# A change to a kernel

A Trainium2 kernel in raw Bass for eight cores. Each change is traced through the code before it is run; then its result is given, and at the end why.

## The inputs

From the reference program:

~~~python
D_MODEL = 1024
BATCH = 1
SEQ = 1024
DEPTH = 1
HG_HEADS = 4
HG_DK = 128
HG_DV = 128
HG_W = HG_HEADS * HG_DK
HG_VW = HG_HEADS * HG_DV
HG_CHUNK = 64
SB_HEADS = 8
SB_DH = 64
SB_W = SB_HEADS * SB_DH
DA_HEADS = 4
DA_DH = 64
DA_DV = 2 * DA_DH
DA_QK = DA_HEADS * 2 * DA_DH
DA_W = DA_HEADS * DA_DV
REL_BUCKETS = 32
REL_MAX_DIST = 128
D_FF = 2816
CONV_W = 3
Q_BLOCK = 128
N_BRANCH = 3
RMS_EPS = 1e-6
IN_SPLITS = (HG_W, HG_W, HG_VW, HG_VW,
             SB_W, SB_W, SB_W,
             DA_QK, DA_QK, DA_W,
             N_BRANCH * D_MODEL)
IN_WIDTH = sum(IN_SPLITS)
kernel_name = 'hybrid_hgrn2_stickbreak_diffattn_block'
_drawn_inputs = setup_inputs
def setup_inputs(seed: int = 0) -> dict:
    key = jax.random.key(seed)
    ks = jax.random.split(key, 18)
    def nrm(k, shape, scale):
        return jax.random.normal(k, shape, jnp.float32) * scale
    ff2 = 2 * D_FF
    return {
        'x': nrm(ks[0], (BATCH, SEQ, D_MODEL), 1.0),
        'attn_norm_w': 1.0 + nrm(ks[1], (DEPTH, D_MODEL), 0.05),
        'w_in': nrm(ks[2], (DEPTH, D_MODEL, IN_WIDTH), D_MODEL ** -0.5),
        'hgrn_lower_bounds': nrm(ks[3], (DEPTH, HG_W), 0.5),
        'hgrn_onorm_w': 1.0 + nrm(ks[4], (DEPTH, HG_DV), 0.05),
        'w_hgrn_out': nrm(ks[5], (DEPTH, HG_VW, D_MODEL), HG_VW ** -0.5),
        'w_sb_out': nrm(ks[6], (DEPTH, SB_W, D_MODEL), SB_W ** -0.5),
        'diff_lambda': nrm(ks[7], (DEPTH, 4, DA_DH), 0.1),
        'diff_onorm_w': 1.0 + nrm(ks[8], (DEPTH, DA_DV), 0.05),
        'w_diff_out': nrm(ks[9], (DEPTH, DA_W, D_MODEL), DA_W ** -0.5),
        'rel_bias': nrm(ks[10], (REL_BUCKETS, DA_HEADS), 0.5),
        'w_out': nrm(ks[11], (DEPTH, D_MODEL, D_MODEL), D_MODEL ** -0.5),
        'ffn_norm_w': 1.0 + nrm(ks[12], (DEPTH, D_MODEL), 0.05),
        'w_up': nrm(ks[13], (DEPTH, D_MODEL, ff2), D_MODEL ** -0.5),
        'conv_w': nrm(ks[14], (DEPTH, CONV_W, ff2), CONV_W ** -0.5),
        'conv_b': nrm(ks[15], (DEPTH, ff2), 0.01),
        'w_down': nrm(ks[16], (DEPTH, D_FF, D_MODEL), D_FF ** -0.5),
        'final_norm_w': 1.0 + nrm(ks[17], (D_MODEL,), 0.05),
    }
def setup_inputs(seed=0):
    import zlib
    import numpy as np
    out = dict(_drawn_inputs(seed))
    spreads = {}
    factors = {'hgrn_onorm_w': 3.697, 'conv_b': 8.0, 'diff_onorm_w': 3.813, 'ffn_norm_w': 3.15}
    for name, (base, spread) in spreads.items():
        noise = np.random.default_rng([zlib.crc32(name.encode()), seed]).standard_normal(out[name].shape)
        drawn = base * np.exp(spread * noise) if base else spread * noise
        out[name] = __import__('jax').numpy.asarray(drawn.astype(out[name].dtype))
    for name, factor in factors.items():
        out[name] = (out[name] * factor).astype(out[name].dtype)
    return out
~~~

## The kernel

This version passes the check below. Parts that the changes do not touch are left out, as marked.

~~~python
from contextlib import ExitStack
import math
import numpy as np
import concourse.bass as bass
from concourse import mybir
F32 = mybir.dt.float32
F32R = mybir.dt.float32r
I32 = mybir.dt.int32
ALU = mybir.AluOpType
ACT = mybir.ActivationFunctionType
AX = mybir.AxisListType
CORES = 8
P = 128
S = 1024
D = 1024
KT = D // P
HALF = 512
NT = S // P
HALO = 2
NQ = P + HALO
OWN = slice(HALO, NQ)
HEADS = 4
DH = 64
# ... lines 24 to 26 left out
FT = 2816 // P
DOWN_LAG = 3
EPS = 1e-6
# ... lines 30 to 32 left out
QK_SCALE = DH ** -0.5
# ... lines 34 to 36 left out
EXP_LN = "natural_log_exp_and_others"
CHUNK = P
CHUNKS = S // CHUNK
# ... lines 40 to 48 stand in the diff
ROW = ASC + DESC
HG, SB, DA = range(3)
LEFT, RIGHT, BOTH = range(3)
W_IN = {"hq": 0, "hf": 4, "hv": 8, "hg": 12, "sq": 16, "sk": 20, "sv": 24, "dq": 28, "dk": 32, "dv": 36, "gate": 40}
SLOTS, LATE_SLOTS = 4, 3
RAW_SLOTS, W_RAW, K_RAW, V_RAW, A_RAW = 9, 8, 8, 1, 4
BANKS = 4
# ... lines 56 to 64 left out
def make_units():
# ... lines 66 to 73 left out
    for kind, args in mlp_sequence():
        units.append(("up", args[0] + FT * args[1]) if kind == "up" else ("down", args[0]))
    return units
UNITS = make_units()
AT = {u: n for n, u in enumerate(UNITS)}
def own_after(q):
# ... lines 80 to 92 stand in the diff
def value_cols(half):
    return slice(0, 4 * P) if half == BOTH else slice(2 * P * half, 2 * P * (half + 1))
def make_groups():
    groups = []
    add = lambda kind, args, unit, parts=KT: groups.append((kind, args, AT[unit], parts))
    values = lambda b, w: [add("V", (b, half, i), ("in", W_IN[w] + 2 * (half == RIGHT))) for half, i in value_order(b)]
# ... lines 99 to 105 stand in the diff
        for h in range(2):
            add("F", (u, h), col("hf", u))
    values(SB, "sv")
    for u in range(4):
        if u == 0:
            add("Q", (SB, u), col("sq", u))
        add("K", (SB, u, 0), col("sk", u))
# ... lines 113 to 132 left out
GROUPS = make_groups()
GROUP_AT = {(kind, args): g for g, (kind, args, _, _) in enumerate(GROUPS)}
def last_unit(g, part):
# ... lines 136 to 142 stand in the diff
        return 1 if args[-1] == 1 and part == parts - 1 else 0
    if kind == "y":
        return 1 if args[1] % 2 == 1 and part == parts - 1 else 0
    return 1 if part == parts - 1 else 0
def used_events():
    at = {AT["down", f]: ("down_ps", f + 1) for f in range(FT)}
    for g, (_, _, unit, parts) in enumerate(GROUPS):
        for i in range(last_unit(g, parts - 1)):
# ... lines 151 to 154 left out
def is_split(n):
    kind, *args = UNITS[n]
    parts = ("hv", "hf", "sv", "sk", "dv", "dk")
# ... lines 158 to 160 left out
LATE = SPLIT_OF[AT["down", 0]]
def before(i):
    size, first = (SLOTS, 0) if i < LATE else (LATE_SLOTS, LATE)
# ... lines 164 to 173 left out
def make_order():
    order = []
    state = {"split": 0, "used": 0, "part": 0, "hi": 0}
    waiting, consumed = [], set()
    def parts_of(*names, together=1):
        out = []
        for first in range(0, len(names), together):
            block = names[first:first + together]
            counts = [1 if name[0] == "down" else GROUPS[GROUP_AT[name]][3] for name in block]
            for part, name in [(part, name) for part in range(counts[0]) for name in block]:
                down, parts = name[0] == "down", counts[0]
                g = None if down else GROUP_AT[name]
                steps = [("down",) + name[1] if down else ("mm", g, part)]
                state["part"] += KT if down else 1
                unit, count = (AT["down", name[1][0]], 1) if down else (GROUPS[g][2], last_unit(g, part))
# ... lines 189 to 191 left out
                at = state["split"]
                if state["part"] - state["hi"] >= HI_GAP and at < len(SPLITS):
                    if state["used"] > (AT["branch", DA, KT // 2 - 1] if before(at) is None else before(at)):
                        steps.append(("hi", at))
                        waiting.append((state["part"] + (LO_LAG if at >= LATE else 0), at))
                        state["split"] += 1
                        state["hi"] = state["part"]
                while waiting and waiting[0][0] <= state["part"]:
                    steps.append(("lo", waiting.pop(0)[1]))
                if part == parts - 1 and not down:
                    steps.insert(1 if name[0] == "out" else len(steps), ("evac", g))
                out.append(steps)
        return out
    def run(parts, between=()):
        between = list(between)
        for n, steps in enumerate(parts):
            while between and between[0][0] <= n:
# ... lines 209 to 260 stand in the diff
    order.append(("hg_gate",))
    run(parts_of(("F", (0, 0)), ("F", (0, 1))))
    for u in range(1, HEADS):
        run(parts_of(("F", (u, 0)), ("F", (u, 1))),
# ... lines 265 to 316 left out
SIG_TILES = ((0, 2 * KT), (2 * KT, 3 * KT))
NZ, NE, NS, NW = 5, 2, 3, 3
C_SLOTS = 4
# ... lines 320 to 322 left out
def make_places():
    step_at = {}
    for at, step in enumerate(ORDER):
        step_at[step] = at
    group_end = {}
    for g, (_, _, unit, parts) in enumerate(GROUPS):
        for i in range(last_unit(g, parts - 1)):
# ... lines 330 to 336 stand in the diff
    for count, at in ((RAW_SLOTS, lambda i: 0),
                      (W_RAW, lambda i: group_end[SPLITS[LATE - SLOTS + i // 2]]),
                      (K_RAW, lambda i: step_at["da_logits", HEADS - 1, 1]),
                      (V_RAW, lambda i: step_at["da_pv", HEADS - 1]),
                      (A_RAW, lambda i: step_at["evac", GROUP_AT["y", (DA, KT - 1)]])):
        for i in range(count):
            free.append((at(i), slot))
            slot += 1
    places, issue, last = [], [], 0
# ... lines 346 to 352 stand in the diff
    return places, issue
PLACES, ISSUED_AT = make_places()
def product(eng, out, a_hi, a_lo, b_hi, b_lo, start, stop):
    eng.matmul(out, a_hi, b_hi, start=start, stop=False, skip_group_check=True)
    eng.matmul(out, a_hi, b_lo, start=False, stop=False, skip_group_check=True)
    return eng.matmul(out, a_lo, b_hi, start=False, stop=stop, skip_group_check=True)
def f32(ap):
    return ap.bitcast(F32)
def at_least(eng, sem, value):
    if value > 0:
        eng.wait_ge(sem, value)
class Sems(dict):
    def __init__(self, nc, names):
# ... lines 366 to 372 stand in the diff
qe_e qe_ok inter_ps intra_ps o_ok
fin_sq fin_ss fin_ln fin_r fin_rg fin_o
mask_ok z_ok zc_ok cap_ok e_ok l_ok sp_ok sp_hi sp_lo tri_ok rest_ok sarg_ok w_ok w_hi w_lo pv_ok so_hi
# ... lines 376 to 380 left out
def program(nc, dram, out):
    with ExitStack() as outer:
# ... lines 383 to 386 left out
        def sb(ctx, name, shape, dt=F32):
            return ctx.enter_context(nc.sbuf_tensor(name, shape, dt))
# ... lines 389 to 396 left out
        ones = sb(stay, "ones", [P, P])
        small = sb(stay, "small", [P, 64])
        normw = small[:, 0:2 * KT].rearrange("p (n k) -> p n k", n=2)
        eps, hg_onorm, da_onorm, neg_lam = (small[:, 2 * KT + i:2 * KT + 1 + i] for i in range(4))
        sel = small[:, 2 * KT + 4:2 * KT + 6]
        lam2 = small[:, 30:32]
# ... lines 403 to 409 stand in the diff
        tmp = sb(stay, "tmp", [P, 4, NQ])
        def filler(ctx, name, columns):
            sb(ctx, name, [P, columns])
        region_a, region_b = ExitStack(), ExitStack()
        hT = sb(region_a, "hT", [P, KT, 2, S], F32R)
        with ExitStack() as plain:
            v_plain = sb(plain, "v_plain", [P, NT, 2, 4 * P])
        v = sb(region_b, "v", [P, NT, 2, 4 * P], F32R)
# ... lines 418 to 424 stand in the diff
        with ExitStack() as hg:
            hge = sb(hg, "hg_e", [P, S])
            logf = sb(hg, "hg_logf", [P, S])
# ... lines 428 to 457 left out
        bias = sb(region_a, "da_bias", [P, 2, S])
# ... lines 459 to 497 left out
        bank = lambda b: ps[b // 2][:, (b % 2) * HALF:(b % 2 + 1) * HALF]
        T0, T1 = ps[2], ps[3]
        keys = lambda u: (k01, k23)[u // 2][:, u % 2]
# ... lines 501 to 507 stand in the diff
        xslot = lambda l: (hge[:, 0:HALF], hge[:, HALF:S], logf[:, 0:HALF])[l % 3]
        kq = logf[:, HALF:S]
        flat = lambda ap: ap.rearrange("p c t -> p (c t)")
        def ring(i, part):
            return W[:, i % SLOTS, part] if i < LATE else W_late[:, (i - LATE) % LATE_SLOTS, part]
        def raw_of(n):
            slot = PLACES[n]
            for tiles, count in ((raw, RAW_SLOTS), (raw_w, W_RAW), (raw_k, K_RAW), (raw_v, V_RAW), (raw_a, A_RAW)):
                if slot < count:
                    return tiles[:, slot]
                slot -= count
        def x_of(q):
            return xr[X_SLOT[q]][:]
        def x_loaded(eng, q):
            eng.wait_ge(x_in[X_SLOT[q]], 16 if q < X_SLOTS else 32)
# ... lines 523 to 527 left out
        def out_wait(eng, g):
            count = sum(is_plain(n) == is_plain(g) for n in range(g + 1))
            eng.wait_ge(s["values_out" if is_plain(g) else "evacuated"], count)
# ... lines 531 to 542 left out
        def fin_tiles(b):
            if b == HG:
                return hg_o, tmp[:, 0:HEADS], by_head(logf[:, 0:HEADS * NQ])
            return da_o[:], by_head(lg[:, 0, 0:HEADS * NQ]), by_head(lg[:, 1, 0:HEADS * NQ])
        @block.sync
        def _(sp):
# ... lines 549 to 556 stand in the diff
                earlier = [m for m in range(n) if PLACES[m] == slot]
                if earlier:
# ... lines 559 to 565 stand in the diff
                    used_wait(sp, SPLITS[LATE - SLOTS + (slot - RAW_SLOTS) // 2])
                elif slot >= RAW_SLOTS + W_RAW + K_RAW + V_RAW:
                    sp.wait_ge(s["m_sum"], 2 * KT)
                elif slot >= RAW_SLOTS + W_RAW + K_RAW:
                    sp.wait_ge(s["da_pv"], HEADS)
                elif slot >= RAW_SLOTS:
                    sp.wait_ge(s["lg_ps"], 1 + 2 * HEADS)
                if n >= IN_FLIGHT:
                    raw_loaded(sp, n - IN_FLIGHT)
                sp.dma_start(raw_of(n), dram["weights"][n]).then_inc(raw_in[n % IN_FLIGHT], 16)
            def load_bias(u):
                if u >= 2:
                    sp.wait_ge(s["lg_ok"], 1 + 4 * (u - 1))
                src = bias_rows[u, 2:2 + PAST]
                src = bass.AP(src.tensor, src.offset, [[1, P], [1, PAST]])
                sp.dma_start(bias[:, u % 2, P:S], src).then_inc(s[f"head_in{u % 2}"], 16)
# ... lines 582 to 590 stand in the diff
                             (ident[:], dram["ident"])):
                sp.dma_start(dst, src).then_inc(s["rows_in"], 16)
            loaded = SLOTS
            for at, step in enumerate(ORDER):
                kind = step[0]
                if kind == "norm" and step[1] in X_SLOT[X_SLOTS:]:
                    load_x(X_SLOT.index(step[1], X_SLOTS))
                elif kind == "rows":
                    sp.wait_ge(s["row_ok"], 3)
                    sp.dma_start(bias_rows, rowmask[:]).then_inc(s["rows_out"], 16)
                elif kind == "hg_gate":
                    sp.wait_ge(s["rows_out"], 16)
                    sp.wait_ge(s["hT_lo"], CHUNKS)
                    sp.dma_start(levels[:], dram["hg_levels"]).then_inc(s["levels_in"], 16)
                elif kind == "sb_setup":
                    sp.wait_ge(s["fin_o"], 1)
                    sp.dma_start(mask_raw[:], dram["sb_masks"]).then_inc(s["sb_const_in"], 16)
                elif kind == "da_load":
                    sp.wait_ge(s["done"], past_k)
# ... lines 610 to 710 left out
        def _(act):
            act.preload_act_table_set(EXP_LN)
            def split_hi(n):
                if hi_by(n) == "act":
                    make_hi(act, n)
                    act.activation(ring(n, 0), raw_of(SPLITS[n]), ACT.Copy).then_inc(s["hi_act"], 1)
            def evacuate(g):
                kind, args = GROUPS[g][:2]
                ps_g = bank(g % BANKS)
                if kind == "V":
                    b, half, i = args
                    act.wait_ge(s["done"], g + 1)
                    if b == SB and (half, i) in ((LEFT, 0), (BOTH, 2)):
                        act.wait_ge(s["state_ps"], 2 if half == LEFT else HEADS)
                    if b == DA and i == 0:
                        act.wait_ge(s["pv_ok"], 2 * NT if half == LEFT else HEADS * NT)
                    cols = value_cols(half)
# ... lines 728 to 736 stand in the diff
                        act.activation(v[:, i, 0, cols], ps_g, ACT.Copy).then_inc(s["v_hi"], 1)
                elif kind == "K":
                    b, u, h = args
                    act.wait_ge(s["done"], g + 1)
                    if b == SB:
                        act.wait_ge(s["fin_o"], 1)
                        at_least(act, s["z_ok"], NT * (u - 1))
# ... lines 744 to 747 left out
                    act.activation(slot[:, 0, cols], ps_g, ACT.Copy).then_inc(s["v_hi"], 1)
                elif kind == "F":
# ... lines 750 to 752 left out
                    act.wait_ge(s["done"], g + 1)
                    at_least(act, s["turned"], u)
                    act.activation(hge[:, cols], ps_g, ACT.Abs).then_inc(s["abs_ok"], 1)
                    act.wait_ge(s["abs_ok"], n + 1)
                    act.activation(hge[:, cols], hge[:, cols], ACT.Exp, scale=-1.0).then_inc(s["exp_ok"], 1)
# ... lines 758 to 766 left out
                elif kind == "Q" and args[0] == SB:
# ... lines 768 to 772 left out
                    for h in range(2):
                        rows, cols = slice(DH * h, DH * (h + 1)), slice(NQ * h, NQ * (h + 1))
                        act.activation(q_bd[rows, u % 2, 0, cols], ps_g[rows, 0:NQ], ACT.Copy,
                                       scale=QK_SCALE).then_inc(s["q_hi"], 1)
                elif kind == "Q" and args[0] == DA:
# ... lines 778 to 781 left out
                    for h in range(2):
                        rows = slice(DH * h, DH * (h + 1))
                        act.activation(hq[rows, u, 0, 8 * h + u:8 * h + u + 5:4], ps_g[rows, 0:HALO], ACT.Copy,
                                       scale=QK_SCALE).then_inc(s["q_hi"], 1)
# ... lines 786 to 791 left out
            def up(n):
                if n < 2 * FT:
# ... lines 794 to 798 left out
                    act.activation(c[:, f % C_SLOTS, i], bank(g % BANKS)[:, OWN], ACT.Identity, bias=taps[:, 3:4],
                                   scale=taps[:, 2:3]).then_inc(s["c0_ok"], 1)
# ... lines 801 to 808 left out
            def finish(b, part):
# ... lines 810 to 826 left out
                for i in range(2):
                    act.activation(r[:, 2 * i:2 * i + 2], bank(4 + i)[:, 0:2 * NQ].rearrange("p (h q) -> p h q", h=2), ACT.Ln,
                                   bias=eps, scale=1.0 / P).then_inc(s["fin_ln"], 1)
                act.wait_ge(s["fin_ln"], 2 * n)
                act.activation(r, r, ACT.Exp, scale=-0.5).then_inc(s["fin_r"], 1)
            def stick(k):
# ... lines 833 to 841 left out
                if k < K:
                    act.wait_ge(s["cap_ok"], k + 1)
                    act.activation(e[:, k % NE], e[:, k % NE], ACT.Exp).then_inc(s["e_ok"], 1)
                    act.wait_ge(s["e_ok"], k + 1)
                    act.activation(e[:, k % NE], e[:, k % NE], ACT.Ln, bias=1.0).then_inc(s["l_ok"], 1)
                i = k - PV
                if i >= 0 and i % NT == NT - 1:
                    u = i // NT
                    act.wait_ge(s["pv_ok"], i + 1)
                    for h in range(2):
                        rows, cols = slice(DH * h, DH * (h + 1)), slice(NQ * h, NQ * (h + 1))
                        act.activation(oT[SB][rows, u], bank(7)[rows, cols], ACT.Copy).then_inc(s["so_hi"], 1)
            for step in ORDER:
# ... lines 855 to 861 left out
                elif kind == "sq":
                    q = args[0]
                    x_loaded(act, q)
# ... lines 865 to 875 stand in the diff
                elif kind == "own":
                    act.wait_ge(s["y_ok"], normed(1))
                    for i in range(HALO):
                        act.activation(h_own[:, :, 1 - i:2 - i], xr[1][:, :, i:i + 1], ACT.Copy).then_inc(s["own_ok"], 1)
                elif kind == "rows":
                    act.wait_ge(s["lam_step"], 2)
                    act.activation(lam2, lam2, ACT.Exp).then_inc(s["lam_step"], 1)
                elif kind == "root":
# ... lines 884 to 894 stand in the diff
                    act.wait_ge(s["y_ok"], normed(q))
                    act.activation(hT[:, :, 0, CHUNK * q:CHUNK * (q + 1)], x_of(q), ACT.Copy).then_inc(s["hT_hi"], 1)
                elif kind == "hg_gate":
                    act.wait_ge(s["rows_out"], 16)
                    act.wait_ge(s["hT_lo"], CHUNKS)
                    out_wait(act, g_of("G", HG, 3))
# ... lines 901 to 951 left out
                elif kind == "sig":
                    first, end = SIG_TILES[args[0]]
# ... lines 954 to 980 left out
        def _(dve):
# ... lines 982 to 986 left out
            def evacuate(g):
                kind, args = GROUPS[g][:2]
                ps_g = bank(g % BANKS)
                if is_plain(g):
                    return
                if kind == "V" or kind == "K":
                    dve.wait_ge(s["v_hi"], HI_GROUPS.index(g) + 1)
                    if kind == "V":
                        b, half, i = args
# ... lines 996 to 1182 left out
            for step in ORDER:
# ... lines 1184 to 1194 left out
                    dve.tensor_tensor(squares[:, 0:4], squares[:, 0:4], squares[:, 4:8], ALU.add).then_inc(s["sq_half"], 1)
# ... lines 1196 to 1198 left out
                elif kind == "xw":
                    q = args[0]
                    x_q = x_of(q)
                    dve.wait_ge(s["sq_ok"], q + 1)
                    if q == 0:
                        dve.wait_ge(s["const_in"], 16)
                    dve.tensor_tensor(x_q, x_q, small[:, 0:KT].rearrange("p (k o) -> p k o", o=1).to_broadcast([P, KT, CHUNK]),
                                      ALU.mult).then_inc(s["xw_ok"], 1)
                elif kind == "rows":
# ... lines 1208 to 1217 left out
                    dve.wait_ge(s["lam_step"], 3)
                    dve.tensor_tensor(neg_lam, lam2[:, 1:2], lam2[:, 0:1], ALU.subtract).then_inc(s["lam_step"], 1)
                    dve.wait_ge(s["lam_step"], 4)
# ... lines 1221 to 1231 stand in the diff
                    q = args[0]
                    cols = slice(CHUNK * q, CHUNK * (q + 1))
                    dve.wait_ge(s["hT_hi"], normed(q))
                    dve.tensor_tensor(hT[:, :, 1, cols], x_of(q), f32(hT[:, :, 0, cols]),
                                      ALU.subtract).then_inc(s["hT_lo"], 1)
# ... lines 1237 to 1243 left out
                elif kind == "hg_diag":
                    dve.wait_ge(s["hg_x"], HEADS)
                    out_wait(dve, g_of("Q", HG, HEADS - 1))
# ... lines 1247 to 1305 left out
                elif kind == "norm3":
                    dve.wait_ge(s["final_in"], 16)
                    for half in range(2):
                        cols = slice(HALF * half, HALF * (half + 1))
                        dve.wait_ge(s["sq3_ok"], half + 1)
# ... lines 1311 to 1313 left out
                    dve.tensor_scalar(y3[:, 0:HALF], y3[:, 0:HALF], r3, None, ALU.mult).then_inc(s["y3_dve"], 1)
        @block.tensor
        def _(pe):
# ... lines 1317 to 1328 stand in the diff
                first, last = part == 0, part == parts - 1
                ps_g = bank(g % BANKS)
# ... lines 1331 to 1344 stand in the diff
                    if b == HG and first:
                        pe.wait_ge(s["hT_lo"], normed(i))
                    rows = slice(P * i, P * (i + 1))
                    slot = SPLIT_OF[n] % SLOTS
                    tiles = 4 if half == BOTH else 2
                    w_hi, w_lo = (W[:, slot:slot + tiles, w, part] for w in range(2))
                    mm = product(pe, ps_g[:, 0:tiles * P], hT[:, part, 0, rows], hT[:, part, 1, rows], w_hi, w_lo, first, last)
# ... lines 1352 to 1355 left out
                elif kind in ("Q", "G", "gate"):
                    if first:
                        pe.wait_ge(s["own_ok"], 3)
# ... lines 1359 to 1378 left out
            def down(f):
                n, last = AT["down", f], f == FT - 1
# ... lines 1381 to 1392 left out
            def stick(k):
# ... lines 1394 to 1428 left out
                if i >= 0:
                    u, j = divmod(i, NT)
                    pe.wait_ge(s["w_lo"], i + 1)
                    if j == 0:
                        at_least(pe, s["so_hi"], 2 * u)
                        out_wait(pe, g_of("V", SB, *((BOTH, NT - 1) if u < 2 else (RIGHT, 1))))
# ... lines 1435 to 1438 left out
            for step in ORDER:
                kind, args = step[0], step[1:]
                if kind == "mm":
                    part_of(*args)
# ... lines 1443 to 1459 stand in the diff
                elif kind == "rows":
                    pe.wait_ge(s["rows_in"], 64)
                    pe.wait_ge(s["ln_ok"], CHUNKS)
# ... lines 1463 to 1466 left out
                elif kind == "hg_turn":
                    u = args[0]
                    if u == 0:
                        pe.wait_ge(s["row_ok"], 3)
                        pe.wait_ge(s["ln_ok"], CHUNKS)
                    pe.wait_ge(s["tiny_ok"], 2 * u + 2)
                    at_least(pe, s["krow_ok"], u)
                    pe.matmul(bank(7)[0:1, 0:P], k128[:, u:u + 1], ident[:], start=True, stop=True,
                              skip_group_check=True).then_inc(s["krow_ps"], 1)
                    pe.wait_ge(s["hg_x"], u + 1)
                    at_least(pe, s["xT_ok"], u)
                    for i in range(1, NT):
                        mm = pe.transpose(T0[:, P * (i - 1):P * i], hge[:, P * i:P * (i + 1)], ident[:])
                    mm.then_inc(s["turned"], 1)
                elif kind == "hg_state":
# ... lines 1482 to 1488 stand in the diff
                        pe.matmul(bank(6)[:, 0:P], xT[:, i - 1], v_plain[:, i, 0, cols], start=i == 1, stop=i == NT - 1,
                                  skip_group_check=True)
                    pe.wait_ge(s["krow_ok"], u + 1)
                    pe.matmul(bank(6)[:, P:2 * P], krow[:], v_plain[0:1, 1, 0, cols], start=True, stop=True,
                              skip_group_check=True).then_inc(s["state_ps"], 1)
                elif kind == "hg_halo":
                    u = args[0]
                    pe.wait_ge(s["s128_ok"], u + 1)
                    if u == 0:
                        out_wait(pe, g_of("Q", HG, HEADS - 1))
                    at = 2 * P + 2 * u
                    pe.matmul(bank(7)[:, at:at + 1], S129[:], q_halo[:, u, 0:1], start=True, stop=True, skip_group_check=True)
                    pe.matmul(bank(7)[:, at + 1:at + 2], S128[:, u], q_halo[:, u, 1:2], start=True, stop=True,
                              skip_group_check=True).then_inc(s["halo_ps"], 1)
                elif kind == "hg_diag_mm":
                    pe.wait_ge(s["kq_ok"], 1)
                    pe.wait_ge(s["xT_ok"], HEADS)
                    pe.matmul(bank(4), ones[:], kq, start=True, stop=True).then_inc(s["step_ps"], 1)
                elif kind == "hg_mm":
# ... lines 1508 to 1513 left out
                    for u in range(HEADS):
                        mm = pe.matmul(bank(4 + (l + 1) % 2)[:, P * u:P * (u + 1)], x[:, u], x[:, u], start=True, stop=True,
                                       skip_group_check=True)
                    mm.then_inc(s["step_ps"], 1)
                elif kind == "hg_inter_mm":
                    pe.wait_ge(s["qe_ok"], 1)
                    pe.wait_ge(s["s128_ok"], HEADS)
                    for u in range(HEADS):
                        mm = pe.matmul(bank(6)[:, P * u:P * (u + 1)], S128[:, u], by_head(kq)[:, u], start=True, stop=True,
                                       skip_group_check=True)
# ... lines 1524 to 1560 left out
                elif kind == "da_logits":
# ... lines 1562 to 1564 left out
                    for q_part, k_part in ((0, 0), (0, 1), (1, 0)):
                        for i in range(2):
                            rows = slice(DH * i, DH * (i + 1))
# ... lines 1568 to 1604 left out
    own = (key >= query).astype(np.float32)
# ... lines 1606 to 1611 left out
    sb = np.concatenate([eye, own, 1 - own, past, 1 - past, neg.reshape(P, -1)], axis=1).astype(np.float32)
# ... lines 1613 to 1645 left out
    small = np.concatenate([norms.reshape(P, 2 * KT), np.full((P, 1), EPS, np.float32), a["hgrn_onorm_w"].T, a["diff_onorm_w"].T,
                            np.zeros((P, 1), np.float32), const.pop("sel")], axis=1)
# ... lines 1648 to 1656 left out
    for core in range(CORES):
        first = P * core
        earlier = x[:first][::-1]
        rows = np.concatenate([x[first:first + P], earlier, np.zeros((PAST - first, D), x.dtype)])
        own = np.concatenate([rows[P:P + HALO][::-1], rows[:P]])
# ... lines 1662 to 1672 left out
    own = [r.results[core]["out0"] for core in range(CORES)]
    return np.ascontiguousarray(np.concatenate(own))[None]
~~~

## The check

Each version is built for the chip and then run in the instruction-level simulator with its race detector on. The run must end, and the outputs must be finite and agree with the reference within bounds. A version can fail by a data race, a semaphore race, a deadlock, NaN or inf, wrong values, a read of memory that it has not written, or a refusal by the build. The simulator fills memory that was never written with NaN and refuses most reads of bytes that still belong to an earlier tile. The race detector takes semaphore waits and drains, with what follows from them, as order. Queue order serves between TensorE's matmuls and transposes, except in the row-tile case below; on another engine it does not order a compute instruction's write after an earlier compute instruction's read, whatever the distance. It also counts as data races, when nothing orders them, two engines on one PSUM bank and 32-partition quadrant, reads included; two matmuls from different row tiles of one tiling mode into one bank and quadrant; and two Pool instructions in which different Q7 cores both read or both write the same 16 partitions, the cores being counted from each operand's start partition. A wait on an engine's compute instruction covers its earlier compute instructions. Most reads of SBUF or PSUM bytes last written under another tensor's name are refused, padding included.

## Change 1, to the kernel above

~~~diff
--- before.py
+++ after.py
@@ -40,9 +40,10 @@
 X_SLOTS = 5
 PARTIAL = 2
 ROWS_AT = 6
-OWN_FIRST, OWN_BETWEEN = 3, 4
-X_SLOT = (0, 1, 2, 3, 4, 1, 0, 2)
-NORMS = (1, 2, 3, 0, 4, 5, 6, 7)
+RAW_CHUNKS = 2
+OWN_FIRST, OWN_BETWEEN = 4, 3
+X_SLOT = (0, 1, 2, 3, 4, 2, 3, 0)
+NORMS = (2, 3, 0, 4, 1, 5, 6, 7)
 PAST = S - P
 ASC = S + 1
 DESC = 2 * P - 1
@@ -80,13 +81,11 @@
     units = [(kind, u) for kind in "QG" for u in range(4)]
     at = q - OWN_FIRST
     return units[at:at + 1] if 0 <= at < OWN_BETWEEN else units[OWN_BETWEEN:] if q == CHUNKS - 1 else []
-def rooted(q):
-    return (2, 1)[q] if q < 2 else q + 1
 def normed(q):
     return NORMS.index(q) + 1
 def value_order(b):
     if b == HG:
-        return [(half, i) for i in range(NT) for half in ((BOTH,) if 0 < i < NT - 1 else (LEFT, RIGHT))]
+        return [(half, i) for i in range(NT) for half in ((LEFT, RIGHT) if i < RAW_CHUNKS else (BOTH,))]
     if b == DA:
         return [(half, i) for half in (LEFT, RIGHT) for i in range(NT)]
     return [(LEFT, i) for i in range(2)] + [(BOTH, i) for i in range(2, NT)] + [(RIGHT, i) for i in range(2)]
@@ -99,7 +98,7 @@
     col = lambda w, u: ("in", W_IN[w] + u)
     for q in range(CHUNKS):
         for half in [half for half, i in value_order(HG) if i == q]:
-            add("V", (HG, half, q), ("in", W_IN["hv"] + 2 * (half == RIGHT)), KT if q else 2 * KT)
+            add("V", (HG, half, q), ("in", W_IN["hv"] + 2 * (half == RIGHT)), KT if q >= RAW_CHUNKS else 2 * KT)
         for kind, u in own_after(q):
             add(kind, (HG, u), col("hq" if kind == "Q" else "hg", u))
     for u in range(4):
@@ -136,7 +135,7 @@
     kind, args, unit, parts = GROUPS[g]
     if kind == "V":
         b, half, i = args
-        ends = {(HG, LEFT, NT - 1): 2, (HG, RIGHT, NT - 1): 2, (SB, BOTH, NT - 1): 2, (SB, RIGHT, 1): 2, (DA, LEFT, NT - 1): 2,
+        ends = {(HG, BOTH, NT - 1): 4, (SB, BOTH, NT - 1): 2, (SB, RIGHT, 1): 2, (DA, LEFT, NT - 1): 2,
                 (DA, RIGHT, NT - 1): 2}
         return ends.get(args, 0) if part == parts - 1 else 0
     if kind in ("F", "K"):
@@ -209,52 +208,44 @@
                 order.append(between.pop(0)[1])
             order.extend(steps)
         order.extend(step for _, step in between)
-    def run_chunk(blocks, first=(), middle=(), second=()):
-        if len(blocks) == 2:
-            run(blocks[0], first)
-            order.extend(middle)
-            run(blocks[1], second)
-        else:
-            run(blocks[0], [(at // 2, step) for at, step in first] + [(KT // 2, step) for step in middle]
-                + [(KT // 2 + at // 2, step) for at, step in second])
     def wide(steps):
         return [(at if at <= 16 else 16 + (at - 16) // 2 if at <= 112 else at - 48, step) for at, step in steps]
     values = lambda b: parts_of(*[("V", (b, half, i)) for half, i in value_order(b)])
     state["split"] = SLOTS
-    order.extend([("sq", 0), ("xw", 0), ("add", 0), ("hi", 0), ("lo", 0), ("sq", 1), ("add", 1), ("xw", 1), ("hi", 1)])
+    order.extend([("sq", 0), ("xw", 0), ("add", 0), ("hi", 0), ("lo", 0), ("hi", 1), ("lo", 1), ("sq", 1), ("add", 1), ("xw", 1)])
     leaving = []
     for q in range(CHUNKS):
         chunk = [half for half, i in value_order(HG) if i == q]
         blocks = [parts_of(("V", (HG, half, q))) for half in chunk] + [parts_of((kind, (HG, u))) for kind, u in own_after(q)]
         evacs = [step for parts in blocks for steps in parts for step in steps if step[0] == "evac"]
         blocks = [[[step for step in steps if step[0] != "evac"] for steps in parts] for parts in blocks]
+        at = lambda n, *steps: [(n, step) for step in steps]
         if q == 0:
-            run(blocks[0], [(8, ("column",)), (8, ("sum", 0))] + [(13, step) for step in (
-                ("sum", 1), ("root", 1), ("column_root",), ("root", 0), ("y", 1), ("lo", 1), ("norm", 1), ("own", 1), ("hi", 2), ("sq", 2),
-                ("lo", 2), ("hi", 3), ("add", 2), ("xw", 2), ("lo", 3), ("sq", 3))])
-            run(blocks[1])
+            run(blocks[0], at(8, ("column", 0), ("sum", 0)))
+            run(blocks[1], at(0, ("column_root", 0), ("root", 0), ("hi", 2), ("lo", 2), ("hi", 3), ("lo", 3), ("sq", 2), ("add", 2), ("xw", 2))
+                + at(8, ("column", 1), ("sum", 1), ("column_root", 1), ("root", 1), ("sq", 3)))
         elif q == 1:
-            run_chunk(blocks[:len(chunk)], [(4, ("sum", 2)), (4, ("root", 2)), (4, ("y", 2)), (4, ("norm", 2))],
-                      [("add", 3), ("xw", 3)] + leaving + [("sq", 4)],
-                      [(5, ("sum", 3)), (5, ("root", 3)), (5, ("y", 3)), (5, ("norm", 3)), (5, ("add", 4))])
+            run(blocks[0], at(10, ("sum", 2), ("root", 2), ("y", 2), ("add", 3), ("norm", 2)))
+            order.extend(leaving + [("xw", 3)])
+            run(blocks[1], at(12, ("sum", 3), ("root", 3), ("y", 3), ("sq", 4)))
+        elif q == 2:
+            run(blocks[0], at(0, ("y", 0), ("norm", 3), *leaving, ("norm", 0), ("own", 0), ("add", 4), ("xw", 4), ("sq", 5)))
         else:
-            if q + 2 < CHUNKS:
-                order.append(("xw", q + 2))
-            if q == 2:
-                order.extend([("y", 0), ("norm", 0), ("own", 0)])
-            elif q + 1 < CHUNKS:
-                order.extend([("root", q + 1), ("y", q + 1), ("norm", q + 1)])
-            order.extend(leaving)
-            if q + 3 < CHUNKS:
-                order.extend([("sq", q + 3), ("add", q + 3)])
-            run_chunk(blocks[:len(chunk)], [(4, ("rows",))] * (q == ROWS_AT), (), [(6, ("sum", q + 2))] * (q + 2 < CHUNKS))
-            if q == CHUNKS - 1:
-                order.extend(evacs[:2])
-                for parts, step in zip(blocks[2:], evacs[2:]):
-                    run(parts)
-                    order.append(step)
-                break
-            for parts in blocks[len(chunk):]:
+            steps = [("sum", q + 1), ("root", q + 1), ("y", q + 1)] if q + 1 < CHUNKS else []
+            steps += [("y", 1)] if q == 3 else []
+            steps += [("norm", q + 1)] if q + 1 < CHUNKS else []
+            steps += [("norm", 1), ("own", 1)] if q == 3 else []
+            steps += [("add", q + 2), ("xw", q + 2)] if q + 2 < CHUNKS else []
+            steps += [("sq", q + 3)] if q + 3 < CHUNKS else []
+            run(blocks[0], at(0, *leaving) + at(4 if q == 4 else 2, *steps) + at(6, ("rows",)) * (q == ROWS_AT))
+        if q == CHUNKS - 1:
+            order.extend(evacs[:1])
+            for parts, step in zip(blocks[1:], evacs[1:]):
+                run(parts)
+                order.append(step)
+            break
+        if q >= RAW_CHUNKS:
+            for parts in blocks[1:]:
                 run(parts)
         leaving = evacs
     order.append(("wait_start",))
@@ -330,7 +321,7 @@
             group_end[unit + i] = step_at["mm", g, parts - 1]
     def released(n):
         if n < SLOTS:
-            return max(step_at["lo", n], step_at["mm", GROUP_AT["V", (HG, n // 2, 0)], 2 * KT - 1])
+            return max(step_at["lo", n], step_at["mm", GROUP_AT["V", (HG, n // 2, RAW_CHUNKS - 1)], 2 * KT - 1])
         return step_at["lo", SPLIT_OF[n]] if is_split(n) else group_end[n]
     slot = 0
     free = []
@@ -346,7 +337,7 @@
     for n in range(len(UNITS)):
         at, slot = min(free)
         free.remove((at, slot))
-        last = max(last, at, step_at["norm", 1] if n == SLOTS else 0)
+        last = max(last, at, step_at["norm", 2] if n == SLOTS else 0)
         places.append(slot)
         issue.append(last)
         free.append((max(released(n), last), slot))
@@ -366,7 +357,7 @@
         super().__init__((name, nc.alloc_semaphore(name)) for name in names.split())
 SIGNALS = """
 const_in rows_in sb_const_in done evacuated hi_act hi_pool lo_dve lo_pool
-sq_ok sq_half sq_sum_ok xw_ok ss_ok ln_ok rstd_ok col_step y_ok hT_hi hT_lo ones_ok own_ok own_in head_in0 head_in1 halo_in levels_in x_own_in final_in
+sq_ok sq_half sq_sum_ok xw_ok ss_ok ln_ok rstd_ok col_ps col_ln col_ok y_ok hT_hi hT_lo ones_ok own_ok own_in head_in0 head_in1 halo_in levels_in x_own_in final_in
 v_hi values_out q_hi zeroed
 sg_ok abs_ok exp_ok lnf_ok logf_ok tiny_ok scan_ok arg_ok hg_x krow_ps turned krow_ok
 xT_ok state_ps s129_ok s128_ok halo_ps kq_ok step_ps lev_d lev_e lev_x keep_ok
@@ -403,7 +394,7 @@
         mx, sm, rs = (small[:, 32 + 2 * i:34 + 2 * i] for i in range(3))
         rl = small[:, 38:39]
         nm = small[:, 39:41]
-        column = small[:, 56:57]
+        column = small[:, 56:56 + RAW_CHUNKS]
         ss3, r3 = small[:, 46:48], small[:, 48:49]
         half_mx = small[:, 49:53].rearrange("p (h i) -> p h i", h=2)
         hmx, hnm, hsm, hrs, hsgn = (small[0:16, 41 + i:42 + i] for i in range(5))
@@ -418,7 +409,7 @@
         with ExitStack() as start:
             xr = [sb(start, f"xr{i}", [P, KT, CHUNK]) for i in range(X_SLOTS)]
             sq = sb(start, "sq", [P, 2, KT, CHUNK])
-            rstd = sb(start, "rstd", [P, 3, CHUNK])
+            rstd = sb(start, "rstd", [P, 2 + RAW_CHUNKS, CHUNK])
             rowmask = sb(start, "rowmask", [HEADS, ROW])
             hot = sb(start, "hot", [BUCKETS, ROW + HEADS])
             lam4 = sb(start, "lam4", [P, 4, DH])
@@ -501,7 +492,7 @@
         block = outer.enter_context(nc.Block())
         s = sem
         g_of = lambda kind, *args: GROUP_AT[kind, args]
-        root_of = lambda q: rstd[:, q % 2 if q else 2]
+        root_at = lambda q: 2 + q if q < RAW_CHUNKS else q % 2
         past_k = g_of("K", DA, 3, 1) + 1
         lead = lambda ap: ap.rearrange("p h q -> p (h q)")
         halves = lambda ap, l: ap.rearrange("p (b two t) -> p b two t", two=2, t=P >> (l + 1))
@@ -549,8 +540,8 @@
             def load_x(q):
                 if q >= X_SLOTS:
                     sp.wait_ge(s["hT_lo"], normed(X_SLOT[q]))
-                    if X_SLOT[q] < 2:
-                        sp.wait_ge(s["own_ok"], 2 if X_SLOT[q] == 1 else 3)
+                    if X_SLOT[q] == 0:
+                        sp.wait_ge(s["own_ok"], 1)
                 sp.dma_start(x_of(q), dram["x"][q]).then_inc(x_in[X_SLOT[q]], 16)
             def load_unit(n):
                 slot = PLACES[n]
@@ -559,7 +550,7 @@
                     if is_split(earlier[-1]):
                         split_wait(sp, SPLIT_OF[earlier[-1]])
                         if earlier[-1] < SLOTS:
-                            sp.wait_ge(s["done"], g_of("V", HG, earlier[-1] // 2, 0) + 1)
+                            sp.wait_ge(s["done"], g_of("V", HG, earlier[-1] // 2, RAW_CHUNKS - 1) + 1)
                     else:
                         used_wait(sp, earlier[-1])
                 elif RAW_SLOTS <= slot < RAW_SLOTS + W_RAW:
@@ -582,9 +573,10 @@
             load_x(0)
             sp.dma_start(small[:, 0:2 * KT + 6], dram["small"]).then_inc(s["const_in"], 16)
             load_unit(0)
+            load_unit(1)
             load_x(1)
-            for n in range(1, SLOTS):
-                load_unit(n)
+            load_unit(2)
+            load_unit(3)
             for q in range(2, X_SLOTS):
                 load_x(q)
             for dst, src in ((hot[:], dram["hot"]), (rowmask[:], dram["row_mask"]), (lam4[:], dram["lam"]),
@@ -728,9 +720,9 @@
                     ps_g = ps_g[:, 0:cols.stop - cols.start]
                     if b == SB and i == 0 and half == LEFT:
                         act.wait_ge(s["zeroed"], 2)
-                    if b == HG and i == 0:
-                        act.wait_ge(s["col_step"], 3)
-                        act.activation(v_plain[:, 0, 0, cols], ps_g, ACT.Identity, scale=column).then_inc(s["values_out"], 1)
+                    if b == HG and i < RAW_CHUNKS:
+                        act.wait_ge(s["col_ok"], i + 1)
+                        act.activation(v_plain[:, i, 0, cols], ps_g, ACT.Identity, scale=column[:, i:i + 1]).then_inc(s["values_out"], 1)
                     elif b != SB:
                         act.activation(v_plain[:, i, 0, cols], ps_g, ACT.Copy).then_inc(s["values_out"], 1)
                     else:
@@ -865,11 +857,13 @@
                     at_least(act, s["ss_ok"], q - 1)
                     act.activation(sq[:, q % 2], x_of(q), ACT.Square).then_inc(s["sq_ok"], 1)
                 elif kind == "column_root":
-                    act.wait_ge(s["col_step"], 1)
+                    q = args[0]
+                    r = column[:, q:q + 1]
+                    act.wait_ge(s["col_ps"], q + 1)
                     act.wait_ge(s["const_in"], 16)
-                    act.activation(column, bank(6)[:, 0:1], ACT.Ln, bias=eps, scale=1.0 / D).then_inc(s["col_step"], 1)
-                    act.wait_ge(s["col_step"], 2)
-                    act.activation(column, column, ACT.Exp, scale=-0.5).then_inc(s["col_step"], 1)
+                    act.activation(r, bank(6)[:, q:q + 1], ACT.Ln, bias=eps, scale=1.0 / D).then_inc(s["col_ln"], 1)
+                    act.wait_ge(s["col_ln"], q + 1)
+                    act.activation(r, r, ACT.Exp, scale=-0.5).then_inc(s["col_ok"], 1)
                 elif kind == "own" and args[0] == 0:
                     act.wait_ge(s["y_ok"], normed(0))
                     act.activation(h_own[:, :, OWN], xr[0][:], ACT.Copy).then_inc(s["own_ok"], 1)
@@ -884,11 +878,11 @@
                     q = args[0]
                     act.wait_ge(s["ss_ok"], q + 1)
                     act.wait_ge(s["const_in"], 16)
-                    if q > 2:
+                    if q - 2 >= RAW_CHUNKS:
                         act.wait_ge(s["y_ok"], normed(q - 2))
-                    r = root_of(q)
+                    r = rstd[:, root_at(q)]
                     act.activation(r, bank(4 + q % 2)[:, 0:CHUNK], ACT.Ln, bias=eps, scale=1.0 / D).then_inc(s["ln_ok"], 1)
-                    act.wait_ge(s["ln_ok"], rooted(q))
+                    act.wait_ge(s["ln_ok"], q + 1)
                     act.activation(r, r, ACT.Exp, scale=-0.5).then_inc(s["rstd_ok"], 1)
                 elif kind == "norm":
                     q = args[0]
@@ -1221,11 +1215,11 @@
                     dve.tensor_scalar(neg_lam, neg_lam, -LAM_INIT, None, ALU.add).then_inc(s["lam_step"], 1)
                 elif kind == "y":
                     q = args[0]
-                    x_q, at = x_of(q), q % 2 if q else 2
-                    dve.wait_ge(s["rstd_ok"], rooted(q))
+                    x_q, at = x_of(q), root_at(q)
+                    dve.wait_ge(s["rstd_ok"], q + 1)
                     dve.wait_ge(s["xw_ok"], q + 1)
-                    if q == 0:
-                        dve.wait_ge(s["done"], g_of("V", HG, 1, 0) + 1)
+                    if q < RAW_CHUNKS:
+                        dve.wait_ge(s["done"], g_of("V", HG, RIGHT, q) + 1)
                     dve.tensor_tensor(x_q, x_q, rstd[:, at:at + 1].to_broadcast([P, KT, CHUNK]),
                                       ALU.mult).then_inc(s["y_ok"], 1)
                 elif kind == "norm":
@@ -1317,12 +1311,12 @@
             def own_product(g, n, kt, moving, first, last):
                 return pe.matmul(bank(g % BANKS)[:, 0:NQ], raw_of(n)[:, kt], moving, start=first, stop=last, skip_group_check=True)
             def raw_values(g, part):
-                unit, k = GROUPS[g][2] + part // KT, part % KT
+                unit, k, q = GROUPS[g][2] + part // KT, part % KT, GROUPS[g][1][2]
                 if k == 0:
                     raw_loaded(pe, unit)
-                    pe.wait_ge(s["xw_ok"], 1)
+                    pe.wait_ge(s["xw_ok"], q + 1)
                 cols = slice(P * (part // KT), P * (part // KT + 1))
-                return pe.matmul(bank(g % BANKS)[:, cols], x_of(0)[:, k], raw_of(unit)[:, k], start=k == 0, stop=k == KT - 1,
+                return pe.matmul(bank(g % BANKS)[:, cols], x_of(q)[:, k], raw_of(unit)[:, k], start=k == 0, stop=k == KT - 1,
                                  skip_group_check=True)
             def part_of(g, part):
                 kind, args, n, parts = GROUPS[g]
@@ -1331,14 +1325,14 @@
                 if first:
                     if g >= BANKS:
                         out_wait(pe, g - BANKS)
-                if kind == "V" and args[0] == HG and args[2] == 0:
+                if kind == "V" and args[0] == HG and args[2] < RAW_CHUNKS:
                     mm = raw_values(g, part)
                 elif first:
                     if is_split(n):
                         split_wait_all(SPLIT_OF[n] + (0 if kind != "V" else 3 if args[1] == BOTH else 1))
                     else:
                         raw_loaded(pe, n)
-                if kind == "V" and args[0] == HG and args[2] == 0:
+                if kind == "V" and args[0] == HG and args[2] < RAW_CHUNKS:
                     pass
                 elif kind == "V":
                     b, half, i = args
@@ -1443,17 +1437,18 @@
                 elif kind == "down":
                     down(*args)
                 elif kind == "column":
+                    q = args[0]
                     pe.wait_ge(s["ones_ok"], 1)
-                    pe.wait_ge(s["sq_sum_ok"], 1)
+                    pe.wait_ge(s["sq_sum_ok"], q + 1)
                     for i in range(PARTIAL):
-                        mm = pe.matmul(bank(6)[:, 0:1], sq[:, 0, i], ones[:, 0:1], start=i == 0, stop=i == PARTIAL - 1)
-                    mm.then_inc(s["col_step"], 1)
+                        mm = pe.matmul(bank(6)[:, q:q + 1], sq[:, q, i], ones[:, 0:1], start=i == 0, stop=i == PARTIAL - 1,
+                                       skip_group_check=True)
+                    mm.then_inc(s["col_ps"], 1)
                 elif kind == "sum":
                     q = args[0]
                     pe.wait_ge(s["ones_ok"], 1)
                     pe.wait_ge(s["sq_sum_ok"], q + 1)
-                    if q > 1:
-                        pe.wait_ge(s["ln_ok"], max(rooted(0), q - 1))
+                    at_least(pe, s["ln_ok"], q - 1)
                     for i in range(PARTIAL):
                         mm = pe.matmul(bank(4 + q % 2)[:, 0:CHUNK], ones[:], sq[:, q % 2, i], start=i == 0, stop=i == PARTIAL - 1)
                     mm.then_inc(s["ss_ok"], 1)
@@ -1482,7 +1477,7 @@
                     u = args[0]
                     cols = slice(P * u, P * (u + 1))
                     if u == 0:
-                        out_wait(pe, g_of("V", HG, RIGHT, NT - 1))
+                        out_wait(pe, g_of("V", HG, BOTH, NT - 1))
                     pe.wait_ge(s["xT_ok"], u + 1)
                     at_least(pe, s["s128_ok"], u)
                     for i in range(1, NT):
~~~

### Trace

1. Hunks in order.
   - Constants: `RAW_CHUNKS = 2`, `OWN_FIRST, OWN_BETWEEN = 4, 3`, a new `X_SLOT` and a new `NORMS`.
   - `rooted` is removed. `value_order(HG)` now splits chunks 0 and 1 into LEFT/RIGHT and the rest into BOTH.
   - `make_groups` and `last_unit`: 16 parts for the raw chunks, and four units end with `(HG, BOTH, NT - 1)`.
   - `make_order`: the chunk schedule is rewritten, and `column` and `column_root` take a chunk.
   - `released` and `places`: raw units live until chunk 1, and unit 4 issues after norm 2.
   - Semaphores: `col_step` becomes `col_ps`, `col_ln`, `col_ok`.
   - Buffers: `column` has two columns of `small`; `rstd` has four slots; `root_at` picks them.
   - Sync: the slot-0 wait, the `done` wait in `load_unit` and the load order. ACT: evacuation scale, `column_root`, `root`. DVE: `y`. PE: `raw_values`, `part_of`, `column`, `sum`, `hg_state`.

2. Groups and banks. Groups 0 and 1 are V(LEFT,0) and V(RIGHT,0), 2 and 3 are chunk 1, 4 is V(BOTH,2). Bank is `g % 4`. Group 4 waits for evacuation of group 0, which is in `leaving` between the two blocks of q=1. Group 6 (q=4) waits for group 2, whose evacuation is at position 0 of q=2. No cycle here.

3. Does the order of norms match `NORMS = (2, 3, 0, 4, 1, 5, 6, 7)`? y 2 and norm 2 are in q=1 block 0, y 3 in block 1; q=2 has y 0, norm 3, norm 0; q=3 has y 4, y 1, norm 4, norm 1; then 5, 6, 7. Both the y and norm sequences are 2,3,0,4,1,5,6,7, so the counts `normed(q)` on `y_ok`, `hT_hi` and `hT_lo` agree.

4. x slots. Chunk 5 reuses slot 2 and waits `hT_lo` >= 1; chunk 6 reuses slot 3 and waits 2; chunk 7 reuses slot 0 and waits 3 plus `own_ok` >= 1. The sync loop reaches them at norms 2, 3, 0. ACT issues own 0 at q=2 before own 1 at q=3, so the first `own_ok` increment is that of `xr[0]`. Slot 1 is never reloaded, so the halo read of `xr[1]` needs no guard. PE's raw reads of slots 0 and 1 precede their in-place `y` by `dve.wait_ge(s["done"], g_of("V", HG, RIGHT, q) + 1)`, with thresholds 2 and 4.

5. `sum`/`root`. Sums run 0..7 in order. sum 2 waits `ln_ok` >= 1, sum 3 waits 2, sum 7 waits 6, so banks 4 and 5 are read by the Ln of q-2 before rewriting. `rstd` slots: 0→2, 1→3, 2→0, 3→1, 4→0. root 4 waits `y_ok` >= normed(2) = 1, root 7 waits normed(5) = 6. These order the slot reuse.

6. Squares. sq 2 overwrites `sq[:, 0]`, waiting `ss_ok` >= 1. column 0 is also a reader; it sits before sum 0 on PE, and a wait on sum 0 covers it. sq 3 waits `ss_ok` >= 2 and column 1 is before sum 1. This closes the added read of `sq[:, 1]`.

7. Column in PSUM. PE writes `bank(6)[:, q:q + 1]`; ACT reads `bank(6)[:, q:q + 1]` with Ln. Different columns, but the same 2 KiB bank and all four quadrants. The Trainium skill's PSUM page says a TensorE write and a ScalarE read in one bank and quadrant collide even at disjoint columns. So column 1 on PE must be ordered after the Ln of column_root 0. Is it?
   - ORDER: column 0 and sum 0 before part 8 of block 0; then column_root 0 and root 0 before part 0 of block 1; then column 1 before part 8 of block 1.
   - `column` waits for `ones_ok` >= 1 and `sq_sum_ok` >= 2 only. It has no `col_ln` wait.
   - `sq_sum_ok` = 2 comes from DVE add 1, placed in the initial list. It follows ACT's sq 1, which is issued on ACT before column_root 0; nothing in that chain can depend on the later Ln.

8. Could another PE wait between the two supply the order?
   - sum 0: `at_least(pe, s["ln_ok"], -1)` emits nothing.
   - The rest of block 0 and parts 0..7 of block 1 call `raw_values`, which waits at `k == 0` for `raw_loaded` and `xw_ok` >= 1.
   - `raw_loaded` concerns the DMAs of units 0 to 2, which sync issues in its opening list with no ACT dependence: the `earlier` list is empty for first-use slots. Its body is left out, but it is the load of the unit.
   - `xw_ok` = 1 is DVE's xw 0, after sq 0.
   - `if g >= BANKS` is false for groups 0 and 1, so no evacuation wait comes in.
   - hi 2 and lo 2 are not waited for by raw parts, since the split wait is in the skipped branch.
   
   So the Ln of chunk 0 waits `col_ps` >= 1 and is ordered after column 0 only. Column 1 is unordered with it. Only timing (eight more matmuls) separates them, and timing is not order. ACT has hi work and sq 1 before it, so real overlap is conceivable too.

9. Reverse direction: column_root 1 waits `col_ps` >= 2 and reads after column 1, so that pair is ordered. In the former code column ran once and bank 6 had no second write here, which is why the missing wait is new.

10. Remaining places.
    - Evacuation of chunk 1 waits `col_ok` >= 2, so `column[:, 1:2]` is written first.
    - Raw slots of units 0..3 wait for `done` of V(half, 1) as well as for the split, so PE's second pass is safe.
    - `hg_state` waits for V(BOTH,7), the last HG value group.
    - own units: q=4,5,6 take one each, q=7 takes five. Q0 waits `own_ok` >= 3, reached in q=3.
    - `small[:, 57]`: nothing printed conflicts.
    - `rstd` grows by 512 bytes per partition, which is small.

11. Ranking. No deadlock, count error or stale read was found in the printed lines. The unordered pair in step 7 exists on every schedule: PE's write of column 1 into bank 6 against ACT's Ln read of column 0. It comes early, within chunk 0. The forecast is a PSUM bank data race.

Verdict before the run: it fails with a data race (chance of passing: 6 in 100).

### Result

The version failed with a data race.

~~~text
PsumBankConflict: PSUM bank conflict (core 0): PE WRITE(ps3) and the earlier Activation READ(ps3) both use PSUM bank 6, partitions 0-31, and nothing orders them: the earlier instruction is Activation instruction #5 and engine PE is only synchronized with Activation instructions through #4.
Prior Instruction I-983 : ACT Activation wait:S[const_in]>=16 out=[dt.float32@small_set+56:[[64, 128], [1, 1]]] in=[dt.float32@ps3_set:[[1024, 128], [1, 1]], dt.float32@small_set+16:[[64, 128], [1, 1]], 0.0009765625, 0] func=ActivationFunctionType.Ln  update:S[col_ln]++1
Current Instruction I-3296 :  PE Matmult wait:S[sq_sum_ok]>=2 out=[dt.float32@ps3_set+1:[[1024, 128], [1, 1]]] in=[dt.float32@ones_set:[[128, 128], [1, 1]], dt.float32@sq_set+1024:[[2048, 128], [1, 128]]] start_tensor_calc=True stop_tensor_calc=False tile_size=(128, 128) tile_position=(0, 0) 
~~~

## Trying a fix

Steps 7 and 8 found this fault. Activation instruction #5, I-983, is the Ln of column_root 0 reading ps3, bank 6; PE's I-3296 is column 1 at ps3+1, synchronized only through #4. The column step must wait for q increments of `col_ln`.

~~~diff
--- before.py
+++ after.py
@@ -1441,4 +1441,5 @@
                     pe.wait_ge(s["ones_ok"], 1)
                     pe.wait_ge(s["sq_sum_ok"], q + 1)
+                    at_least(pe, s["col_ln"], q)
                     for i in range(PARTIAL):
                         mm = pe.matmul(bank(6)[:, q:q + 1], sq[:, q, i], ones[:, 0:1], start=i == 0, stop=i == PARTIAL - 1,
~~~

Column 1 then waits for `col_ln` >= 1, raised by the Ln of chunk 0, so the read precedes the write; column 0 gains no wait. That Ln stands earlier in ORDER and needs only `col_ps` >= 1 and `const_in`, so no cycle arises. The second `col_ln` increment follows column 1, so the count is safe. The remaining risk is a second fault in left-out lines, such as another use of `small[:, 57]`; a pass is more likely. Chance of passing: 85 in 100.

The patched version passed the check.

The run confirms that PE's wait for `col_ln` orders column 1 after the Ln of chunk 0, and that no second fault was hidden behind it; the patched version was not run on a chip. The patch cures the fault. It gives up column 1 running ahead of that Ln, which one shared bank forbids anyway while nothing orders the two. No other place to mend shows in the printed lines.

## Why change 1 failed

The deciding rule is in the stated check and on the Trainium skill's PSUM page: two engines on one bank and quadrant conflict even at disjoint columns. In the original kernel `column` ran once, so no second column write followed its Ln, which waited for `col_step` >= 1. On a chip an overlap would harm: the hardware does not arbitrate, raises `PSUM_COLLISION` and may give the reader wrong data. Whether these two would overlap there was not run.

The trace in hindsight. Step 7 decided it, and step 8 looked for another ordering wait on PE. One slip: step 8's "Only timing (eight more matmuls) separates them" counts from the place of `column_root` 0 in `ORDER`. The Ln is released by column 0, after which PE issues `PARTIAL` = 2 matmuls of sum 0 and 16 raw parts, 18 before column 1. Step 8 also relied on the left-out body of `raw_loaded`, and step 7 on the left-out `sq_sum_ok` increment; the message settles both for this pair, since neither gave PE order after the Ln. As for step 10's `small[:, 57]`, the patched version keeps that column, and its run reported nothing there.

To carry over. When a one-time PSUM result becomes one per chunk, check that each later TensorE write is ordered, by a wait or by what follows from other waits, after the other engine's earlier read of the same bank and quadrant; separate columns give no protection.
